# A change to a kernel

A Trainium2 kernel in raw Bass. Each change is traced through the code before it is run; then its result is given, and at the end why.

## The inputs

From the reference program:

~~~python
D_MODEL = 1024
BATCH = 1
SEQ = 512
DEPTH = 2
GRID_W = 64
CTX_LEN = 256
D_FF = 4 * D_MODEL
N_MOD = 6
MLA_HEADS = 8
QK_NOPE = 64
QK_ROPE = 32
QK_DIM = QK_NOPE + QK_ROPE
V_DIM = 64
MLA_WIDTH = MLA_HEADS * V_DIM
Q_LORA = 256
KV_LORA = 128
AXIS_DIM = QK_ROPE // 2
ROPE_THETA = 10000.0
Q_BLOCK = 128
SM_SCALE = 1.0 / math.sqrt(QK_DIM)
CONF_WIDTH = 256
CONF_K = 31
SC_WIDTH = 256
SC_K = 3
MIX_WIDTH = MLA_WIDTH + CONF_WIDTH + SC_WIDTH
Q_END = Q_LORA
KV_START = Q_END
KV_END = KV_START + KV_LORA
ROPE_END = KV_END + QK_ROPE
CONF_END = ROPE_END + 2 * CONF_WIDTH
IN_WIDTH = CONF_END + 3 * SC_WIDTH
EPS = 1e-6
DN_HEADS = 4
DN_DK = 128
DN_DV = 128
DN_CONV = 4
DN_CHUNK = 64
DN_WIDTH = DN_HEADS * DN_DV
POOL_WINDOWS = (2, 4, 8, 16)
POOL_GROUP = 128
POOL_WIDTH = POOL_GROUP * len(POOL_WINDOWS)
SA_HEADS = 4
SA_HEAD_DIM = 128
SA_WIDTH = SA_HEADS * SA_HEAD_DIM
IDX_HEADS = 4
IDX_DIM = 64
TOPK_MAX = 256
NORM_EPS = 1e-6
N_BRANCH = 3
BRANCH_WIDTH = 512
def setup_inputs(seed=0):
    out = dict(first_inputs(seed))
    for name, value in second_inputs(seed + 1).items():
        if name != "x":
            out[name + "_2"] = value
    return out
def setup_inputs(seed=0):
    import zlib
    import numpy as np
    out = dict(_drawn_inputs(seed))
    spreads = {}
    factors = {'g_q': 7.514,
     'conf_dw_b': 5.848,
     'conf_ln_g': 3.876,
     'conf_ln_b': 8.0,
     'norm_g_2': 3.262,
     'gate_b_2': 8.0,
     'dn_onorm_2': 8.0,
     'q_norm_2': 8.0,
     'k_norm_2': 8.0}
    for name, (base, spread) in spreads.items():
        noise = np.random.default_rng([zlib.crc32(name.encode()), seed]).standard_normal(out[name].shape)
        drawn = base * np.exp(spread * noise) if base else spread * noise
        out[name] = jnp.asarray(drawn.astype(out[name].dtype))
    for name, factor in factors.items():
        out[name] = (out[name] * factor).astype(out[name].dtype)
    return out
~~~

## The kernel

This version passes the check below. Parts that the changes do not touch are left out, as marked.

~~~python
import math
from contextlib import ExitStack
import numpy as np
import concourse.bass as bass
from concourse import mybir
L = 2
NH, QD = 8, 96
BIG = 1.0e30
SMALL = -3.0e38
MARK = -3.3e38
SM1 = 1.0 / math.sqrt(96.0)
SM2 = 128.0 ** -0.5
# ... lines 13 to 27 left out
        for key, cols in IN1[:1] if last_ctx else IN1:
# ... lines 29 to 54 left out
        for key in ("sm", "qa", "ka", "va", "za", "ub", "zb"):
# ... lines 56 to 60 left out
        for key in ("kc", "qc", "vc", "zc"):
# ... lines 62 to 130 left out
    def transpose(self, *a):
        COUNT[0] += 1
        return self.e.transpose(*a)
# ... lines 134 to 137 left out
class Engine:
    def __init__(self, eng, sem, chain, task):
        self.eng, self.sem, self.chain, self.seen, self.task = eng, sem, chain, {}, task
    def wait(self, *toks):
        for t in toks:
            if t is None:
                continue
            if isinstance(t, list):
                self.wait(*t)
                continue
            sem, value = t
            if self.seen.get(sem.name, 0) < value:
                self.seen[sem.name] = value
                self.eng.wait_ge(sem.h, value)
    def __call__(self, make, *waits):
        self.wait(*waits)
        if self.chain:
            self.wait(self.last())
        self.sem.n += 1
        make(self.eng).then_inc(self.sem.h, 1)
        self.task[0].lasts[self.sem.name] = (self.sem, self.sem.n)
        return (self.sem, self.sem.n)
    def quiet(self, make, *waits):
        self.wait(*waits)
        make(self.eng)
    def dma(self, make, sem, *waits):
        self.wait(*waits)
# ... lines 165 to 171 left out
        self.gb, self.small, self.st, self.lasts = banks, small, st, {}
class Scope:
    def __init__(self, arena, task):
        self.arena, self.task, self.held = arena, task, []
# ... lines 176 to 202 left out
def program(nc, a_wbig, a_wmod, a_x, a_ctx, a_cv, a_cols1, a_cols2, a_rows2, a_const, a_out, stop=None):
# ... lines 204 to 211 left out
    with ctx:
        names = [0]
        arena = Arena((nc.sbuf_base + 31) // 32 * 32, nc.sbuf_top // 32 * 32)
        task = [None]
# ... lines 216 to 218 left out
        def sb(shape, dt=f32, stack=None):
            names[0] += 1
            a, b, toks = arena.take(4 * int(np.prod(shape[1:])))
            (stack or whole).held.append((a, b))
            for e_ in (V, A, G, S):
                e_.wait(*toks)
            return nc.alloc_sbuf_tensor_at(f"t{names[0]}", shape, dt, offset=a)
        def sem(name):
            return Sem(ctx.enter_context(nc.semaphore(name)), name)
        V, A, G, P, S = (Engine(e, sem(n), n in ("s_v", "s_a", "s_g"), task) for e, n in ((nc.vector, "s_v"), (nc.scalar, "s_a"), (nc.gpsimd, "s_g"),
                                                        (nc.tensor, "s_p"), (nc.sync, "s_s")))
        P.eng = Px(P.eng)
        X = sb([128, 4, 1024])
        first = scope()
        XC = sb([128, 2, 1024], stack=first)
        AH, AL = sb([128, 8, 512], f32r), sb([128, 8, 512], f32r)
# ... lines 235 to 243 left out
        MODS = [sb([128, 48, 2], stack=first) for _ in range(L)]
        SA1S = [sb([128, 2, 8, 2], stack=first) for _ in range(L)]
        GPS = [sb([128, 2, 8, 2], stack=first) for _ in range(L)]
# ... lines 247 to 255 left out
        ident = con("ident")
# ... lines 257 to 262 left out
        task[0] = main
        def pair():
            sm = task[0].small
            n = next(n for n in sm if n % 2 == 0 and n + 1 in sm and not busy[n] and not busy[n + 1])
            sm.remove(n)
            sm.remove(n + 1)
            sm += [n, n + 1]
            busy[n] = busy[n + 1] = True
            return PS[:, 512 * n:512 * n + 1024], n, bfree[n] + bfree[n + 1]
        def free_pair(n, toks):
            for m in (n, n + 1):
                busy[m] = False
                bfree[m] = list(toks)
# ... lines 276 to 361 left out
        GAP = (8, 6, 4)
# ... lines 363 to 371 left out
        def gap(n):
            if task[0] is main:
                for _ in range(n):
                    next(fill["work"], None)
# ... lines 376 to 384 left out
        def gemm(key, mode, act, T, tiles, w, evac, ready):
            aH, aL = act
            nb = T // 128 if mode == "TM" else w // 128
            MARKS.append((key, COUNT[0]))
            GB, gfree = [BK[n] for n in task[0].gb], bfree
            for kh in range(tiles // 2):
                u = use(key)
                split(u)
                split(u + 1)
                if u + 2 < state["fetched"]:
                    split(u + 2)
                s, hi, lo, t1, t2 = split_of[u]
                hi3, lo3 = hi.rearrange("p (k n) -> p k n", k=2), lo.rearrange("p (k n) -> p k n", k=2)
                for k in range(2):
                    kk = 2 * kh + k
                    P.wait(t1, t2, ready[kk] if isinstance(ready, dict) else ready)
                    for b in range(nb):
                        if kk == 0:
                            P.wait(gfree[task[0].gb[b]])
                        for n, (wp, ap) in enumerate(((hi3, aH), (hi3, aL), (lo3, aH))):
                            if mode == "TM":
                                lhs, rhs = ap[:, kk, 128 * b:128 * b + 128], wp[:, k, :]
                                out = GB[b][:, 0:w]
                            else:
                                lhs, rhs = wp[:, k, 128 * b:128 * b + 128], ap[:, kk, 0:T]
                                out = GB[b][:, 0:T]
                            first, final = kk == 0 and n == 0, kk == tiles - 1 and n == 2
                            def mm(e, out=out, lhs=lhs, rhs=rhs, first=first, final=final):
                                return e.matmul(out, lhs, rhs, start=first, stop=final)
                            if n == 2 and (final or (k == 1 and b == nb - 1)):
                                tok = P(mm)
                            else:
                                P.quiet(mm)
                        if kk == tiles - 1:
                            gfree[task[0].gb[b]] = evac(b, GB[b], tok)
                        if b % 2:
                            tick()
                            if later and task[0] is main:
                                later.pop(0)()
                            yield
                w_free[s] = [tok]
            MARKS.append(("." + key, COUNT[0]))
            return tok
        def rstd(out, ss, n, inv, eps, *waits):
            t = V(lambda e: e.tensor_scalar(out, ss, inv, eps, ALU.mult, ALU.add), *waits)
            return G(lambda e: e.tensor_tensor(out, out, half[:, 0:n], ALU.pow), t)
        def sumsq(src, junk, out, *waits):
            return A(lambda e: e.activation(junk, src, ACT.Square, accum_out=out), *waits)
        t0 = G(lambda e: e.memset(half[:, :], -0.5))
        for e_ in (V, A, G, P):
            e_.wait(loaded)
        P.wait(t0)
        th = main.st[:, 0:16].rearrange("p (a b) -> p a b", a=8)
        t1 = A(lambda e: e.activation(th, SCV[:, :, :], ACT.Tanh, scale=0.5))
        t1 = V(lambda e: e.tensor_scalar(th, th, 0.5, 0.5, ALU.mult, ALU.add), t1)
        scv_ready = V(lambda e: e.tensor_tensor(SCV[:, :, :], SCV[:, :, :], th, ALU.mult), t1)
        def fence():
            toks = list(task[0].lasts.values())
            for e_ in (V, A, G, P):
                e_.wait(*toks)
        s_mod = [sem(f"s_mod{n}") for n in range(16)]
        modtok = {}
        def modulation(i, slots, lo, hi):
# ... lines 448 to 459 left out
            def turn(j, a):
                rw = rows[j % 2]
                B, bn, w0 = bank()
                P.wait(a, w0)
                used[j % 2] = P(lambda e: e.transpose(B[:, 0:2], rw[:, :], ident[0:2, 0:2]))
                t = A(lambda e: e.activation(MODS[i][:, j, :], B[:, 0:2], ACT.Identity, bias=bm[:, j:j + 1]),
# ... lines 466 to 471 left out
            for j in range(lo, hi):
                W, rw = ring[j % slots], rows[j % 2]
                B, bn, w0 = bank()
                P.wait(got[j], scv_ready, w0)
                for k in range(8):
                    def mm(e, k=k):
                        return e.matmul(B[0:2, 0:128], SCV[:, k, :], W[:, k, :], start=(k == 0), stop=(k == 7))
                    tok = P(mm) if k == 7 else P.quiet(mm)
                a = A(lambda e: e.activation(rw[:, :], B[0:2, 0:128], ACT.Copy), tok, used[j % 2])
# ... lines 481 to 489 left out
        def derived(i, j, t):
            out, m = modtok.setdefault(i, []), j // 24
            if j % 24 == 15:
                gp, sc_ = c1(("g_pre_mix", "g_pre_mlp")[m], i), MODS[i][:, 24 * m + 8:24 * m + 16, :]
                t = G(lambda e: e.tensor_scalar(SA1S[i][:, m, :, :], sc_, 1.0, None, ALU.add), t)
                out.append(G(lambda e: e.tensor_tensor(SA1S[i][:, m, :, :], SA1S[i][:, m, :, :],
                                                       gp.unsqueeze(2).to_broadcast([128, 8, 2]), ALU.mult), t))
            if j % 24 == 23:
                gq, gt = c1(("g_post_mix", "g_post_mlp")[m], i), MODS[i][:, 24 * m + 16:24 * m + 24, :]
                out.append(G(lambda e: e.tensor_tensor(GPS[i][:, m, :, :], gt,
                                                       gq.unsqueeze(2).to_broadcast([128, 8, 2]), ALU.mult), t))
        def first_modulation():
            sc = scope()
            W = [sb([128, 8, 128], stack=sc) for _ in range(16)]
            row = [sb([2, 512], stack=sc) for _ in range(2)]
# ... lines 505 to 514 left out
            for g in range(4):
                B, bn, w0 = bank()
                P.wait(scv_ready, w0)
                for j in range(4 * g, 4 * g + 4):
                    P.wait(got[j])
# ... lines 520 to 522 left out
                rw = row[g % 2]
                a = A(lambda e: e.activation(rw[:, :], B[0:2, :], ACT.Copy), tok, used[g % 2])
                free_bank(bn, a)
                B, bn, w0 = bank()
                P.wait(a, w0)
                for q in range(4):
                    used[g % 2] = P(lambda e: e.transpose(B[:, 2 * q:2 * q + 2], rw[:, 128 * q:128 * q + 128],
                                                          ident[0:2, 0:2]))
                t = V(lambda e: e.tensor_tensor(MODS[0][:, 4 * g:4 * g + 4, :],
                                                B[:, 0:8].rearrange("p (a b) -> p a b", b=2),
                                                bm[:, 4 * g:4 * g + 4].unsqueeze(2).to_broadcast([128, 4, 2]),
                                                ALU.add), used[g % 2])
                free_bank(bn, t)
                derived(0, 4 * g + 3, t)
            sc.close()
        def store_split(src, k, dst, tmp_free, *waits):
            h, l = dst
            t1 = V(lambda e: e.tensor_copy(h, src), *waits)
            t2 = G(lambda e: e.tensor_tensor(l, src, h.bitcast(f32), ALU.subtract), t1, *waits)
            return [t1, t2]
        def prep(x, nt, scale, shift, stk, afree):
            T = 128 * nt
            A.wait(afree)
            J, jn, w0 = pair()
            tk = None
            for t in range(nt):
                tk = sumsq(x[:, t, :], J[:, :], task[0].st[:, t:t + 1], w0 if t == 0 else None)
            free_pair(jn, [tk])
            r = task[0].st[:, 8:8 + nt]
            tr = rstd(r, task[0].st[:, 0:nt], nt, 1.0 / 1024, 1e-6, tk)
            gap(GAP[2])
            xn = [sb([128, nt, 128], stack=stk) for _ in range(2)]
# ... lines 555 to 575 stand in the diff
                    e1 = A(lambda e: e.activation(f[:, :], B[:, 0:T], ACT.Identity, bias=shift(k),
                                                  scale=scale(k)), tok, tfree[k % 2])
                free_bank(bn, e1)
                ready[k] = store_split(f[:, :], k, (AH[:, k, 0:T], AL[:, k, 0:T]), None, e1, afree)
                gap(k < GAP[0])
                tfree[k % 2] = ready[k]
            return ready
        def row_of(col, stk, *waits):
            row = sb([128, 1024], stack=stk)
            Q, qn, w0 = pair()
            P.wait(w0, *waits)
            P.wait(modtok[0], modtok.get(1))
            for j in range(8):
                tok = P(lambda e: e.matmul(Q[:, 128 * j:128 * j + 128],
                                           col[:, j:j + 1].to_broadcast([128, 128]), ident, start=True, stop=True))
# ... lines 591 to 608 stand in the diff
            a = V(lambda e: e.tensor_tensor(ta, p1, co, ALU.mult), *waits)
            b = V(lambda e: e.tensor_tensor(tb, p2, si, ALU.mult))
            c = G(lambda e: e.tensor_tensor(tc, p2, co, ALU.mult), *waits)
            d = G(lambda e: e.tensor_tensor(td, p1, si, ALU.mult))
            u = V(lambda e: e.tensor_tensor(d1, ta, tb, ALU.subtract), a, b, c, d)
            return [u, V(lambda e: e.tensor_tensor(d2, tc, td, ALU.add), c, d)]
        def transposes(out, srcs, waits):
            P.wait(*waits)
            for j, (o, s_) in enumerate(zip(out, srcs)):
                f = (lambda e, o=o, s_=s_: e.transpose(o, s_, ident))
                if j < len(srcs) - 1:
                    P.quiet(f)
                else:
                    return P(f)
        def attention1(qtm, ktm, Vb, nk, nt, Z8, stk, finish, aside):
# ... lines 624 to 626 left out
            PT = [sb([128, nk * 128], stack=stk) for _ in range(2)]
            sm = task[0].st
            free_h, free_p, free_t, free_s = [[], []], [None] * 3, [None] * 2, [None] * 3
            nh = (nk + 1) // 2 * 128
            was = task[0].small
            task[0].small = list(range(8))
            kq = {}
            def load_head(h, last):
                b = h % 2
                Q, qn, w0 = pair()
                tok = transposes([Q[0:96, 128 * t:128 * t + 128] for t in range(nt)],
                                 [qtm[:, t, 96 * h:96 * h + 96] for t in range(nt)], [w0])
                eq = A(lambda e: e.activation(QT[b][:, :], Q[0:96, 0:128 * nt], ACT.Copy), tok, free_h[b])
                got, at = [eq], eq
                for k0 in range(0, nk, 4):
# ... lines 642 to 648 left out
                    got.append(at)
                if h < 2:
                    for k0 in range(0, nk, 4):
# ... lines 652 to 656 left out
                        got.append(at)
                free_pair(qn, [at, eq])
                kq[h] = got
            def logits(u):
                h, t = divmod(u, nt)
                b, n, m = h % 2, u % 3, u % 2
                Q, qn, w0 = pair()
                P.wait(w0, kq[h])
# ... lines 665 to 670 left out
                mx, nm, rs, ri = (sm[:, 32 + 4 * n + j:33 + 4 * n + j] for j in range(4))
                a = V(lambda e: e.tensor_reduce(mx, lg, AX.XY, ALU.max), tok, free_s[n])
                a = V(lambda e: e.tensor_scalar(nm, mx, -SM1, None, ALU.mult), a)
                te = A(lambda e: e.activation(PP[m][:, :].rearrange("p (a n) -> p a n", a=2), lg, ACT.Exp,
                                              bias=nm, scale=SM1, accum_out=rs), a, free_p[m])
                return Q, qn, te, rs, ri
            def turned(u, job):
                Q, qn, te, rs, ri = job
                n, m = u % 3, u % 2
                tn = V(lambda e: e.reciprocal(ri, rs), te)
# ... lines 681 to 684 left out
                ev = [A(lambda e: e.activation(PT[m][:, 0:c], Q[:, 0:c], ACT.Copy), tok, free_t[m])]
                if nk > 4:
                    ev.append(V(lambda e: e.tensor_copy(PT[m][:, 512:128 * nk], Q[:, 512:128 * nk]), tok, free_t[m]))
                return Q, qn, ev, ri, tn
            def valued(u, job):
                Q, qn, ev, ri, tn = job
                h, t = divmod(u, nt)
                m = u % 2
                P.wait(ev)
# ... lines 694 to 700 left out
                free_pair(qn, [o] + ev)
                return o
            P.wait(A.last(), V.last(), G.last())
# ... lines 704 to 719 left out
            task[0].small = was
        def mix1(i, s, x, nt, Z8, qtm, ktm, Vb, zT, zsc, last_ctx):
            T = 128 * nt
            t_off = 0 if s else 2
            rope = not s
            sub = scope()
            ready = prep(x, nt, lambda k: SA1S[i][:, 0, k, s:s + 1], lambda k: MODS[i][:, k, s:s + 1], sub, modtok[i])
            z = Z8[:, 0:416 * nt].rearrange("p (t n) -> p t n", t=nt)
            zt = []
            def ev_z(b, B, tok):
                t = A(lambda e: e.activation(z[:, b, 0:416], B[:, 0:416], ACT.Copy), tok)
                zt.append(t)
                return [t]
            yield from gemm("zt", "TM", (AH, AL), T, 8, 416, ev_z, ready)
            sub.close()
            sub = scope()
            sub2 = scope()
            J = sb([128, 256], stack=sub2)
# ... lines 738 to 770 left out
            if not last_ctx:
# ... lines 772 to 808 left out
                def ev_sc(b, B, tok):
# ... lines 810 to 818 left out
                    for k in range(1, 3):
                        t = V(lambda e, k=k: e.scalar_tensor_tensor(S2[:, c, :], H2[:, c, k:k + T], W3[:, c, k:k + 1],
                                                                    S2[:, c, :], ALU.mult, ALU.add), t)
                    hs[b] = t
                    return [hs[b]]
                yield from gemm("sc", "FM", (AH, AL), T, 8, 512, ev_sc, ready)
# ... lines 825 to 827 left out
                adone = yield from gemm("sb", "FM", (AH, AL), T, 8, 256, ev_sb, ready)
            co = con("r1c").rearrange("p (t h c) -> p t h c", t=4, h=2)
            si = con("r1s").rearrange("p (t h c) -> p t h c", t=4, h=2)
            if not last_ctx:
                us = [use("wq"), use("wq")]
                Wq = [RAW[u % NR][:, 0:768].rearrange("p (k n) -> p k n", k=2) for u in us]
                for t in range(nt):
                    Q, qn, w0 = pair()
                    P.wait(parts[us[0]], parts[us[1]], w0, zr)
                    for hf in range(2):
                        for k in range(2):
                            tok = P(lambda e: e.matmul(Q[:, 512 * hf:512 * hf + 384], zT[:, k, 128 * t:128 * t + 128],
                                                       Wq[hf][:, k, :], start=(k == 0), stop=(k == 1)))
                    ev = A(lambda e: e.activation(qtm[:, t, :].rearrange("p (a n) -> p a n", a=2),
                                                  Q[:, :].rearrange("p (a n) -> p a n", a=2)[:, :, 0:384], ACT.Copy), tok)
                    free_pair(qn, [ev])
                    if rope:
                        v = qtm[:, t, :].rearrange("p (h n) -> p h n", h=8)[:, :, 64:96]
                        v = v.rearrange("p h (b a c) -> p h b a c", b=2, a=2)
                        rotate((v[:, :, :, 0, :], v[:, :, :, 1, :]), v[:, :, :, 0, :], v[:, :, :, 1, :],
                               co[:, t, :, :].unsqueeze(1).to_broadcast([128, 8, 2, 8]),
                               si[:, t, :, :].unsqueeze(1).to_broadcast([128, 8, 2, 8]),
                               [x_[:, :, :, :] for x_ in rt], [ev, V.last(), G.last()])
# ... lines 851 to 854 left out
            for t in range(nt):
                Q, qn, w0 = pair()
                P.wait(parts[u], w0, zr)
                for hf in range(2):
                    tok = P(lambda e: e.matmul(Q[:, 512 * hf:512 * hf + 512], zT[:, 2, 128 * t:128 * t + 128],
                                               RAW[u % NR][:, 512 * hf:512 * hf + 512], start=True, stop=True))
                q3 = Q[:, :].rearrange("p (h n) -> p h n", h=8)
                k3 = ktm[:, t_off + t, 0:512].rearrange("p (h n) -> p h n", h=8)
                e1 = A(lambda e: e.activation(k3, q3[:, :, 0:64], ACT.Copy), tok)
                e2 = V(lambda e: e.tensor_copy(Vb[:, t_off + t, :].rearrange("p (h n) -> p h n", h=8),
                                               q3[:, :, 64:128]), tok, e1)
                free_pair(qn, [e1, e2])
            release_raw(u, tok)
            if last_ctx:
                sub2.close()
                sub.close()
# ... lines 871 to 876 left out
            def put(src, c0, t, *waits):
# ... lines 878 to 881 left out
                h, l = (x_[:, c0:c0 + 4, 128 * t:128 * t + 128] for x_ in (AH, AL))
                a = V(lambda e: e.tensor_tensor(v, B.rearrange("p (c n) -> p c n", c=4),
                                                g_br[:, c0:c0 + 4].unsqueeze(2).to_broadcast([128, 4, 128]),
# ... lines 885 to 890 left out
            def conv_tail():
                free = []
                for t in range(nt):
                    ts, s_ = slice(128 * t, 128 * t + 128), cst[:, t, :]
# ... lines 895 to 897 left out
                    a = A(lambda e: e.activation(m1[:, :], B, ACT.Copy), tok, free)
# ... lines 899 to 903 left out
                    a = G(lambda e: e.tensor_scalar(s_[:, 8:9], s_[:, 7:8], 1e-6, None, ALU.add), a)
# ... lines 905 to 908 left out
                    a = G(lambda e: e.tensor_tensor(u, u, G_ln[:, 1, :], ALU.add), a)
                    yield
                    c = A(lambda e: e.activation(m2[:, :], u, ACT.Tanh, scale=0.5), a)
                    a = G(lambda e: e.tensor_scalar(m2[:, :], m2[:, :], 0.5, 0.5, ALU.mult, ALU.add), c)
                    a = G(lambda e: e.tensor_tensor(u, u, m2[:, :], ALU.mult), a)
                    yield
                    c = sumsq(u, m2[:, :], s_[:, 9:10], a)
                    c = sumsq(v, m2[:, :], s_[:, 10:11], c)
                    a = G(lambda e: e.tensor_scalar(s_[:, 11:13], s_[:, 9:11], 1.0 / 256, 1e-6, ALU.mult, ALU.add), c)
# ... lines 918 to 923 left out
            def finish(t, o):
                src = at[:, t, :]
                B, bn, w0 = bank()
                ss, rr_ = cst[:, t, 13:14], cst[:, t, 14:15]
                a = sumsq(src, B, ss, o, w0)
                free_bank(bn, a)
                a = G(lambda e: e.tensor_scalar(rr_, ss, 1.0 / 512, 1e-6, ALU.mult, ALU.add), a)
                a = G(lambda e: e.tensor_tensor(rr_, rr_, half[:, 0:1], ALU.pow), a)
                a = V(lambda e: e.tensor_scalar(src, src, rr_, None, ALU.mult), a)
                put(src, 0, t, a)
            end_fill()
            asub = scope()
            at = Z8[:, 0:512 * nt].rearrange("p (t n) -> p t n", t=nt)
            tail = conv_tail()
            yield from attention1(qtm, ktm, Vb, 2 if s else 6, nt, at, asub, finish, tail)
            run(tail)
# ... lines 940 to 964 stand in the diff
            for g in range(4):
                done = {}
                for hf in range(2):
                    def ev(b, B, tok, hf=hf):
                        kk = 4 * hf + b
                        q = r[kk % 3]
                        a = A(lambda e: e.activation(q[:, :], B[:, 0:T], ACT.Relu), tok, rfree[kk % 3])
                        c = V(lambda e: e.tensor_tensor(q[:, :], q[:, :], q[:, :], ALU.mult), a)
                        done[kk] = store_split(q[:, :], kk, (BH[:, kk, :], BL[:, kk, :]), None, c, bfree)
                        rfree[kk % 3] = done[kk]
                        return [a]
                    yield from gemm("w1", "FM", (AH, AL), T, 8, 512, ev, ready)
                for hf in range(2):
                    def ev(b, B, tok, hf=hf, g=g):
                        y = Y[:, b, 512 * hf:512 * hf + 512]
                        if g == 0:
# ... lines 981 to 991 stand in the diff
            for i in range(L):
                B, bn, w0 = bank()
                P.wait(w0)
                for j, name in enumerate(("conf_ln_g", "conf_ln_b")):
                    for c in range(2):
                        col = c1(name, i)[:, c:c + 1].to_broadcast([128, 128])
                        tok = P(lambda e: e.matmul(B[:, 256 * j + 128 * c:256 * j + 128 * c + 128], col, ident,
                                                   start=True, stop=True))
                t = A(lambda e: e.activation(LN[i][:, :, :].rearrange("p a b -> p (a b)"), B[:, :], ACT.Copy), tok)
                free_bank(bn, t)
        def block1():
# ... lines 1003 to 1006 left out
            for e_ in (V, A, G):
                e_.wait((s_in, s_in.n))
            ln_rows()
            start_fill(modulation(0, 4, 16, 24), 0.25)
            for i in range(L):
# ... lines 1012 to 1014 left out
                own = scope()
                Z8 = sb([128, 1024], stack=own)
                qtm = sb([128, 2, 768], stack=own)
                zsc = scope()
                zT = sb([128, 3, 256], stack=zsc)
                if i == 0:
                    ready = yield from mix1(i, 1, XC, 2, Z8, qtm, ktm, Vb, zT, zsc, False)
                    sub = scope()
# ... lines 1023 to 1030 stand in the diff
                zsc.close()
                own.close()
                if i == 0:
                        own = scope()
                Z8 = sb([128, 2048], stack=own)
                qtm = sb([128, 4, 768], stack=own)
                zsc = scope()
                zT = sb([128, 3, 512], stack=zsc)
                ready = yield from mix1(i, 0, X, 4, Z8, qtm, ktm, Vb, zT, zsc, False)
                own.close()
                stk.close()
                stk = scope()
                y = sb([128, 4, 1024], stack=stk)
# ... lines 1044 to 1051 stand in the diff
                if i == 0:
                    fill["rate"] = MR
                    yield from mlp(i, 1, XC, 2)
                yield from mlp(i, 0, X, 4)
                end_fill()
                if stop == f"mlp{i}":
                    return
        def silu_psum(dst, B, tok, *waits):
            a = A(lambda e: e.activation(dst, B, ACT.Tanh, scale=0.5), tok, *waits)
            b = G(lambda e: e.tensor_scalar(dst, dst, 0.5, 0.5, ALU.mult, ALU.add), a)
            return V(lambda e: e.tensor_tensor(dst, B, dst, ALU.mult), b)
        hgb = []
        def gates(i, n, hf, GT, gt, ready, gfree_):
            bt = hgb[i][:, :]
            def ev_g(b, B, tok):
                c = A(lambda e: e.activation(GT[:, b, :], B, ACT.Tanh, scale=0.5,
                                             bias=bt[:, 8 * n + 4 * hf + b:8 * n + 4 * hf + b + 1]), tok,
                      gfree_.get(b))
                gt[b] = G(lambda e: e.tensor_scalar(GT[:, b, :], GT[:, b, :], 0.5, 0.5, ALU.mult, ALU.add), c)
                return [c]
            yield from gemm("gate", "FM", (AH, AL), 512, 8, 512, ev_g, ready)
        def branch(first, hf, GT, gt, M, Y, yready, mt):
            gf = {}
            def ev_b(b, B, tok):
                m = M[:, 4 * hf + b, :]
                if first:
                    gf[b] = mt[4 * hf + b] = V(lambda e: e.tensor_tensor(m, B, GT[:, b, :], ALU.mult), tok, gt[b])
                    return [gf[b]]
                a = V(lambda e: e.tensor_tensor(GT[:, b, :], B, GT[:, b, :], ALU.mult), tok, gt[b])
                gf[b] = mt[4 * hf + b] = V(lambda e: e.tensor_tensor(m, m, GT[:, b, :], ALU.add), a, mt[4 * hf + b])
                return [a]
            yield from gemm("br", "FM", Y, 512, 4, 512, ev_b, yready)
            return gf
        def delta_in(i, F, ready):
            sub = scope()
            U = sb([128, 4, 515], stack=sub)
# ... lines 1088 to 1092 left out
            tmp, tfree = [sb([128, 512], stack=sub) for _ in range(2)], [None, None]
            for n, key in enumerate(("qa", "ka", "va")):
                def ev(b, B, tok, n=n):
                    a = A(lambda e: e.activation(U[:, b, 3:515], B[:, :], ACT.Copy), tok, ufree[b])
# ... lines 1097 to 1102 left out
                def conv(n, b, a):
                    f, w = F[n][:, b, :], cw[:, 4 * n + b, :]
                    t = V(lambda e: e.tensor_scalar(f, U[:, b, 0:512], w[:, 0:1], None, ALU.mult), a, tz)
                    for k in range(1, 4):
                        t = V(lambda e, k=k: e.scalar_tensor_tensor(f, U[:, b, k:k + 512], w[:, k:k + 1], f,
                                                                    ALU.mult, ALU.add), t)
                    ufree[b] = t
                def silu(n, b):
                    f, q = F[n][:, b, :], tmp[b % 2][:, :]
                    c = A(lambda e: e.activation(q, f, ACT.Tanh, scale=0.5), ufree[b], tfree[b % 2])
                    t = G(lambda e: e.tensor_scalar(q, q, 0.5, 0.5, ALU.mult, ALU.add), c)
                    tfree[b % 2] = V(lambda e: e.tensor_tensor(f, f, q, ALU.mult), t)
                yield from gemm(key, "FM", (AH, AL), 512, 8, 512, ev, ready)
            flush()
            sub.close()
        def delta(i, F, SM, SZ, za):
# ... lines 1119 to 1125 left out
            tbe = V(lambda e: e.tensor_scalar(be[:, :, :], be[:, :, :], 0.5, 0.5, ALU.mult, ALU.add), a)
            t = V(lambda e: e.tensor_tensor(gg[:, :, :], SM[:, :, 4:8],
                                            r2("dt_bias_2", i).unsqueeze(1).to_broadcast([128, 4, 4]), ALU.add))
# ... lines 1129 to 1133 left out
            t = V(lambda e: e.scalar_tensor_tensor(gg[:, :, :], gg[:, :, :], 0.0, gt[:, :, :], ALU.max, ALU.add), c)
            t = V(lambda e: e.tensor_tensor(gg[:, :, :], gg[:, :, :],
                                            ea[:, :].unsqueeze(1).to_broadcast([128, 4, 4]), ALU.mult), t)
# ... lines 1137 to 1144 left out
            def bc(col):
                return col.unsqueeze(2).to_broadcast([128, 4, 128])
            def mask(ap):
                return ap.unsqueeze(1).to_broadcast([128, 4, 128])
            def mm4(o, lhs, rhs, *waits):
                P.wait(*waits)
                for h in range(4):
                    def mm(e, h=h):
                        return e.matmul(o[:, 128 * h:128 * h + 128], lhs[:, h, :], rhs[:, h, :], start=True, stop=True)
                    tok = P(mm) if h == 3 else P.quiet(mm)
                return tok
            def turn4(o, src, *waits):
                return transposes([o[:, 128 * h:128 * h + 128] for h in range(4)], [src[:, h, :] for h in range(4)],
                                  list(waits))
            def rstd_g(out, ss, inv, *waits):
                t = G(lambda e: e.tensor_scalar(out, ss, inv, 1e-6, ALU.mult, ALU.add), *waits)
# ... lines 1161 to 1165 left out
            def chunk(n, D, s_):
                cs = slice(128 * n, 128 * n + 128)
                qT, kT, vb = (F[j][:, :, cs] for j in range(3))
                kn, T, Lm, LT, AT, TT, X = (D[j] for j in range(7))
                GR = T
                prev = list(task[0].lasts.values())
# ... lines 1172 to 1188 left out
                P.wait(w0)
# ... lines 1190 to 1247 left out
                for s in range(1, 7):
# ... lines 1249 to 1257 left out
                    def mmh(o, lhs, rhs, odd, *waits):
                        P.wait(*waits)
# ... lines 1260 to 1303 left out
                P.wait(w0, tqg, tv, tAT)
# ... lines 1305 to 1328 left out
            def lane(ns):
                D = [h4(sb([128, 512], stack=stk)[:, :]) for _ in range(7)]
# ... lines 1331 to 1338 left out
        def pooling(i, SZ, ready):
# ... lines 1340 to 1347 left out
            def ev(b, B, tok):
# ... lines 1349 to 1382 left out
        def sparse_in(i, SM, SZ, KT, QT, VV, IQ, IK, wi, ready, ya):
            sub = scope()
# ... lines 1385 to 1390 left out
            def heads(key, TM, gname):
# ... lines 1392 to 1394 left out
                def ev(b, B, tok):
# ... lines 1396 to 1404 left out
                def squares(b, a):
                    ss, rr_ = sm[:, 4 * b:4 * b + 4], sm[:, 16 + 4 * b:20 + 4 * b]
# ... lines 1407 to 1411 left out
                def scaled(b):
                    tm = TM[:, b, :].rearrange("p (h n) -> p h n", h=4)
                    rr_ = sm[:, 16 + 4 * b:20 + 4 * b]
                    a = V(lambda e: e.tensor_tensor(tm, tm, rr_.unsqueeze(2).to_broadcast([128, 4, 128]), ALU.mult),
                          got[b])
                    sqf[1 + b] = a
                    got[b] = V(lambda e: e.tensor_tensor(tm, tm, g, ALU.mult), a)
# ... lines 1419 to 1461 left out
        def sparse(i, SZ, KT, QT, VV, IQ, IK, wi, out):
# ... lines 1463 to 1468 left out
            PP, PT = sb([128, 2, 512], stack=stk), sb([128, 2, 512], stack=stk)
# ... lines 1470 to 1472 left out
            def select(t):
                nk, sc, bias = 128 * (t + 1), scs[0], biases[t % 2]
                cs = slice(128 * t, 128 * t + 128)
# ... lines 1476 to 1501 left out
            def attend(t):
                nk, bias = 128 * (t + 1), biases[t % 2]
                cs = slice(128 * t, 128 * t + 128)
                for hp in range(2):
# ... lines 1506 to 1511 left out
                    mx, nm, rs, ri = (sm[:, 16 + 2 * j:18 + 2 * j] for j in range(4))
# ... lines 1513 to 1516 left out
                    a = V(lambda e: e.tensor_reduce(mx, PP[:, :, 0:nk], AX.X, ALU.max), a)
                    a = G(lambda e: e.tensor_scalar(nm, mx, -SM2, None, ALU.mult), a)
                    for j in range(2):
                        te = A(lambda e: e.activation(PP[:, j, 0:nk], PP[:, j, 0:nk], ACT.Exp, bias=nm[:, j:j + 1],
                                                      scale=SM2, accum_out=rs[:, j:j + 1]), a)
                    yield
                    tr = V(lambda e: e.reciprocal(ri, rs), te)
                    for j in range(2):
# ... lines 1525 to 1527 left out
                        e_ = A(lambda e: e.activation(PT[:, j, 0:nk], B[:, 0:nk], ACT.Copy), tk, free["t"])
# ... lines 1529 to 1532 left out
                    P.wait(w0, e_)
# ... lines 1534 to 1539 left out
                    a = V(lambda e: e.tensor_tensor(O[:, 256 * hp:256 * hp + 256].rearrange("p (h n) -> p h n", h=2),
                                                    B[:, 0:256].rearrange("p (h n) -> p h n", h=2),
                                                    ri.unsqueeze(2).to_broadcast([128, 2, 128]), ALU.mult),
                          tk, tr, free["o"])
# ... lines 1544 to 1548 left out
                ty = V(lambda e: e.tensor_tensor(SZ[:, :, cs], B.rearrange("p (h n) -> p h n", h=4), SZ[:, :, cs],
                                                 ALU.mult), free["o"])
                free_bank(bn, ty)
                out.append(ty)
# ... lines 1553 to 1563 left out
        def to_branch(SZ, Y, waits):
            return {c: store_split(SZ[:, c, :], c, (Y[0][:, c, :], Y[1][:, c, :]), None, waits) for c in range(4)}
        def block2():
            first.close()
            for i in range(L):
                hgb.append(sb([128, 24]))
                t = V(lambda e: e.tensor_scalar(hgb[i][:, :], c2("gate_b_2", i), 0.5, None, ALU.mult))
                A.wait(t)
            for i in range(L):
# ... lines 1573 to 1578 left out
                sub = scope()
                ready = prep(X, 4, lambda k: c2("norm_g_2", i)[:, k:k + 1], None, sub, [])
                def ev_s(b, B, tok):
                    return [A(lambda e: e.activation(SM[:, b, :], B[:, 0:332], ACT.Copy), tok)]
                yield from gemm("sm", "TM", (AH, AL), 512, 8, 332, ev_s, ready)
                sub.close()
# ... lines 1585 to 1588 left out
                def pool_part():
                    def ev_za(b, B, tok):
                        za.append(silu_psum(SZ[:, b, :], B, tok))
                        return [za[-1]]
                    yield from gemm("za", "FM", (AH, AL), 512, 8, 512, ev_za, ready)
                    sub, zsc = scope(), scope()
                    SZ1 = sb([128, 4, 512], stack=zsc)
                    pt = yield from pooling(i, SZ1, ready)
                    Y = [sb([128, 4, 512], f32r, sub) for _ in range(2)]
                    yr = to_branch(SZ1, Y, list(pt.values()))
                    zsc.close()
                    GT = sb([128, 4, 512], stack=sub)
                    gf = {}
                    for hf in range(2):
                        gt = {}
                        yield from gates(i, 1, hf, GT, gt, ready, gf)
                        gf = yield from branch(True, hf, GT, gt, M, Y, yr, mt)
                    sub.close()
# ... lines 1607 to 1614 left out
                yield from sparse_in(i, SM, SZ, KT, QT, VV, IQ, IK, wi[:, :, :], ready, list(yra.values()))
# ... lines 1616 to 1619 left out
                def gate_part():
                    sub = scope()
                    GT = sb([128, 4, 512], stack=sub)
                    gf = {}
                    for hf in range(2):
                        gt = {}
                        yield from gates(i, 0, hf, GT, gt, ready, gf)
                        gf = yield from branch(False, hf, GT, gt, M, YA, yra, mt)
                    sub.close()
                    ysc.close()
                    for hf in range(2):
                        g2[hf] = (sb([128, 4, 512], stack=gsc), {})
                        yield from gates(i, 2, hf, g2[hf][0], g2[hf][1], ready, {})
                both(gate_part(), sparse(i, SZ, KT, QT, VV, IQ, IK, wi[:, :, :], yc), R2_)
                asc.close()
                Y = [sb([128, 4, 512], f32r, gsc) for _ in range(2)]
                yr = to_branch(SZ, Y, yc)
                for hf in range(2):
                    yield from branch(False, hf, g2[hf][0], g2[hf][1], M, Y, yr, mt)
                mr = {k: store_split(M[:, k, :], k, (AH[:, k, :], AL[:, k, :]), None, mt[k], P.last())
                      for k in range(8)}
                gsc.close()
                for hf in range(2):
                    def ev(b, B, tok):
                        xs = X[:, b, 512 * hf:512 * hf + 512]
                        return [V(lambda e: e.tensor_tensor(xs, xs, B, ALU.add), tok)]
                    yield from gemm("wout", "TM", (AH, AL), 512, 8, 512, ev, mr)
                base.close()
                if stop == f"l{i}":
                    return
        R1, R2_, MR, LATE = 0.6, 0.4, 0.1, 0
        if stop != "b2only":
            run(block1())
        else:
            load_rest()
            for e_ in (V, A, G):
                e_.wait((s_in, s_in.n))
# ... lines 1657 to 1660 left out
        if stop is None or stop[0] in "bl":
# ... lines 1662 to 1664 left out
        S.wait(V.last(), A.last(), G.last(), P.last())
        t = S.dma(lambda e: e.dma_start(a_out.rearrange("b (t p) d -> p (b t) d", p=128), X[:, :, :]), s_out)
        S.wait(t)
        for p in s_raw:
            if p.n:
                S.wait((p, p.n))
def pack(inputs):
    a = {k: np.asarray(v) for k, v in inputs.items()}
    def unit(u):
        _, name, index, row, tiles, cols = u
# ... lines 1675 to 1677 left out
        m = np.concatenate([m[row:row + 128 * tiles, c0:c1] for c0, c1 in cols], axis=1)
# ... lines 1679 to 1701 left out
def kernel(**inputs):
# ... lines 1703 to 1706 left out
    args = [nc.dram_tensor(k, v.shape, mybir.dt.from_np(v.dtype), kind="ExternalInput").ap()
            for k, v in arrays.items()]
    args.append(nc.dram_tensor("out_0", (1, 512, 1024), mybir.dt.float32, kind="ExternalOutput").ap())
# ... lines 1710 to 1712 left out
~~~

## The check

Each version is built for the chip and then run in the instruction-level simulator with its race detector on. The run must end, and the outputs must be finite and agree with the reference within bounds. A version can fail by a data race, a semaphore race, a deadlock, NaN or inf, wrong values, a read of memory that it has not written, or a refusal by the build. The simulator fills memory that was never written with NaN and refuses most reads of bytes that still belong to an earlier tile.

## Change 1, to the kernel above

~~~diff
--- before.py
+++ after.py
@@ -555,21 +555,20 @@
             tm = [sb([128, T], stack=stk) for _ in range(2)]
             xfree, tfree = [None, None], [[], []]
             ready = {}
+            xt = {}
+            def scaled(k):
+                y = xn[k % 2]
+                xt[k] = V(lambda e: e.tensor_tensor(y[:, :, :], x[:, :, 128 * k:128 * k + 128],
+                                                    r.unsqueeze(2).to_broadcast([128, nt, 128]), ALU.mult),
+                          tr, xfree[k % 2])
+            scaled(0)
             for k in range(8):
                 y, f = xn[k % 2], tm[k % 2]
-                a = V(lambda e: e.tensor_tensor(y[:, :, :], x[:, :, 128 * k:128 * k + 128],
-                                                r.unsqueeze(2).to_broadcast([128, nt, 128]), ALU.mult),
-                      tr, xfree[k % 2])
                 B, bn, w0 = bank()
-                P.wait(a, w0)
-                for t in range(nt):
-                    def tp(e, t=t):
-                        return e.transpose(B[:, 128 * t:128 * t + 128], y[:, t, :], ident)
-                    if t < nt - 1:
-                        P.quiet(tp)
-                    else:
-                        tok = P(tp)
-                xfree[k % 2] = tok
+                tok = xfree[k % 2] = transposes([B[:, 128 * t:128 * t + 128] for t in range(nt)],
+                                                [y[:, t, :] for t in range(nt)], [xt[k], w0])
+                if k < 7:
+                    scaled(k + 1)
                 if shift is None:
                     e1 = A(lambda e: e.activation(f[:, :], B[:, 0:T], ACT.Copy, scale=scale(k)), tok, tfree[k % 2])
                 else:
@@ -591,18 +590,21 @@
             t = A(lambda e: e.activation(row[:, :], Q[:, :], ACT.Copy), tok)
             free_pair(qn, [t])
             return row, t
-        def residual(x, y, nt, row, trow, stk, ready):
-            J, jn, w0 = pair()
+        rs = sb([128, 16], stack=first)
+        def residual(x, y, nt, row, trow, halves):
+            gap(GAP[1])
+            ss = rs[:, 0:2 * nt].rearrange("p (t h) -> p t h", h=2)
+            r = rs[:, 8:8 + nt]
+            a = V(lambda e: e.tensor_tensor(r, ss[:, :, 0], ss[:, :, 1], ALU.add), halves)
+            tr = rstd(r, r, nt, 1.0 / 1024, 1e-6, a)
             for t in range(nt):
-                tk = sumsq(y[:, t, :], J[:, :], task[0].st[:, t:t + 1], w0 if t == 0 else None, ready)
-            free_pair(jn, [tk])
-            gap(GAP[1])
-            r = task[0].st[:, 8:8 + nt]
-            tr = rstd(r, task[0].st[:, 0:nt], nt, 1.0 / 1024, 1e-6, tk)
-            for t in range(nt):
-                a = V(lambda e: e.scalar_tensor_tensor(y[:, t, :], y[:, t, :], r[:, t:t + 1], row[:, :],
-                                                       ALU.mult, ALU.mult), tr, trow)
-                V(lambda e: e.tensor_tensor(x[:, t, :], x[:, t, :], y[:, t, :], ALU.add), a)
+                if row is None:
+                    V(lambda e: e.scalar_tensor_tensor(x[:, t, :], y[:, t, :], r[:, t:t + 1], x[:, t, :],
+                                                       ALU.mult, ALU.add), tr)
+                else:
+                    a = V(lambda e: e.scalar_tensor_tensor(y[:, t, :], y[:, t, :], r[:, t:t + 1], row[:, :],
+                                                           ALU.mult, ALU.mult), tr, trow)
+                    V(lambda e: e.tensor_tensor(x[:, t, :], x[:, t, :], y[:, t, :], ALU.add), a)
         def rotate(dst, p1, p2, co, si, tmp, waits):
             d1, d2 = dst
             ta, tb, tc, td = tmp
@@ -940,25 +942,24 @@
             asub.close()
             sub.close()
             return {k: done[k // 4 * 4] for k in range(8)}
-        def project(key, nt, y, ready, act=None):
+        def project(key, nt, y, ready, row, trow):
             yt = []
             for hf in range(2):
                 def ev(b, B, tok):
-                    if b % 2:
-                        t = A(lambda e: e.activation(y[:, b, 512 * hf:512 * hf + 512], B[:, :], ACT.Copy), tok)
-                    else:
-                        t = V(lambda e: e.tensor_copy(y[:, b, 512 * hf:512 * hf + 512], B[:, :]), tok)
-                    yt.append(t)
-                    return [t]
-                yield from gemm(key, "TM", act or (AH, AL), 128 * nt, 8, 512, ev, ready)
+                    cs = slice(512 * hf, 512 * hf + 512)
+                    t = V(lambda e: e.tensor_tensor(y[:, b, cs], B[:, :], row[:, cs], ALU.mult), tok, trow)
+                    a = A(lambda e: e.activation(B[:, :], B[:, :], ACT.Square,
+                                                 accum_out=rs[:, 2 * b + hf:2 * b + hf + 1]), t)
+                    yt.extend([t, a])
+                    return [t, a]
+                yield from gemm(key, "TM", (AH, AL), 128 * nt, 8, 512, ev, ready)
             return yt
         def mlp(i, s, x, nt):
             T = 128 * nt
             stk = scope()
-            row, trow = row_of(GPS[i][:, 1, :, s], stk)
+            ready = prep(x, nt, lambda k: SA1S[i][:, 1, k, s:s + 1], lambda k: MODS[i][:, 24 + k, s:s + 1], stk, modtok[i])
             BH, BL = sb([128, 8, T], f32r, stk), sb([128, 8, T], f32r, stk)
             Y = sb([128, nt, 1024], stack=stk)
-            ready = prep(x, nt, lambda k: SA1S[i][:, 1, k, s:s + 1], lambda k: MODS[i][:, 24 + k, s:s + 1], stk, modtok[i])
             r = [sb([128, T], stack=stk) for _ in range(3)]
             rfree = [None] * 3
             bfree, cnt = None, 0
@@ -981,11 +982,17 @@
                             ytok[(b, hf)] = V(lambda e: e.tensor_copy(y, B[:, :]), tok)
                         else:
                             ytok[(b, hf)] = V(lambda e: e.tensor_tensor(y, B[:, :], y, ALU.add), tok, ytok[(b, hf)])
-                        return [ytok[(b, hf)]]
+                        t = ytok[(b, hf)]
+                        if g == 3:
+                            ytok[(b, hf)] = A(lambda e: e.activation(B[:, :], y, ACT.Square,
+                                                                     accum_out=rs[:, 2 * b + hf:2 * b + hf + 1]), t)
+                        return [t, ytok[(b, hf)]]
                     if g == 0 and hf == 0:
                         ytok = {}
                     bfree = yield from gemm("w2", "TM", (BH, BL), T, 8, 512, ev, done)
-            residual(x, Y, nt, row, trow, stk, list(ytok.values()))
+                if g == 0:
+                    row, trow = row_of(GPS[i][:, 1, :, s], stk)
+            residual(x, Y, nt, row, trow, list(ytok.values()))
             stk.close()
         LN = [sb([128, 2, 256], stack=first) for _ in range(L)]
         def ln_rows():
@@ -1023,8 +1030,8 @@
                     y = sb([128, 2, 1024], stack=sub)
                     row, trow = row_of(GPS[i][:, 0, :, 1], sub)
                     start_fill(modulation(0, 4, 24, 48), 0.2)
-                    yt = yield from project("wo", 2, y, ready)
-                    residual(XC, y, 2, row, trow, sub, yt)
+                    yt = yield from project("wo", 2, y, ready, row, trow)
+                    residual(XC, y, 2, None, None, yt)
                     sub.close()
                 else:
                     yield from mix1(i, 1, XC, 2, Z8, qtm, ktm, Vb, zT, zsc, True)
@@ -1044,8 +1051,8 @@
                 row, trow = row_of(GPS[i][:, 0, :, 0], stk)
                 if i == 0:
                     start_fill(modulation(1, 6, 0, 48), 0.0)
-                yt = yield from project("wo", 4, y, ready)
-                residual(X, y, 4, row, trow, stk, yt)
+                yt = yield from project("wo", 4, y, ready, row, trow)
+                residual(X, y, 4, None, None, yt)
                 stk.close()
                 if stop == f"mix{i}":
                     return
~~~

### Trace

1. Hunks in order.
- `prep`: the scaling of `x` moves into `scaled(k)`, issued one k ahead. It touches `xn[0..1]`, `xt`, `xfree` and the small banks, and uses `transposes`.
- `residual`: the Square pass, its `pair()` and `task[0].st` go. A new `rs` [128,16] in `first` holds half-row sums in columns 0:2nt and r in 8:8+nt. There is a branch for `row is None`.
- `project`: V multiplies B by `row` into y, then A squares B in place with accumulation into `rs`.
- `mlp`: `row_of` leaves the head, `prep` becomes the first call after `scope()`, and `row_of` comes after g=0. At g=3, A squares y into B with accumulation into `rs`.
- `block1`: the `project` and `residual` calls follow the new signatures.

2. `scaled` in `prep`. Before the loop, `scaled(0)` writes xn[0]. At k=0, P waits `xt[0], w0`, transposes, sets `xfree[0]`, and `scaled(1)` writes xn[1] with `xfree[1]` None. At k=1, `scaled(2)` writes xn[0] after `xfree[0]`, which is the token of transposes 0. At k=6, `scaled(7)` waits `xfree[1]` from k=5. At k=7 nothing is issued. Could xn be overwritten while P reads it? No, since `xfree` carries the last transpose's token, and the Trainium skill on the tensor engine states that matmuls complete in program order. The `y` inside `scaled` is its own local, so the loop's `y` is untouched.

3. `rs` layout. With nt=4, `2 * b + hf` covers 0..7 and r is 8..11. With nt=2 the sums are 0..3 and r is 8..9. The view `(t h)` puts the halves of t at 2t and 2t+1, which matches. Every column is written before the sum: `halves` holds all eight A tokens in `project` (`yt.extend([t, a])`), and in `mlp` each `ytok[(b, hf)]` becomes the A token at g=3. `rs` lives in `first`, closed only at the start of `block2`, and `residual` is used only in `block1`.

4. Reuse of `rs`. Can a later A accumulator write overtake a residual's V read of the sums? The A instruction waits `t`, a V evacuation issued after that residual. V is built with `chain` true, so each V instruction waits for the previous V token, and `t` implies the reads are done. For r, V writes it, G raises it after `t`, and the multiplies wait `tr`. The next V write is later on the chained V. Nothing is open here.

5. In-place Square in PSUM. V reads B with `tok`; A then reads and writes B after `t`; `gfree` receives `[t, a]`, so P reuses the bank only after both. At g=3 in `mlp`, A reads y after `t` and writes B after V has read it; the return is again both tokens. These are fp32 writes by ScalarE to PSUM, which are legal. V has only one PSUM input in `B * row`.

6. Arithmetic. The old factor was y·r·row with r from raw y. The new y already holds raw·row, and the squares come from raw B. `row is None` gives x = y·r + x, the same value. In `mlp`, y stays raw, the squares are of raw y, and row is applied at the end. These agree.

7. `row_of` after g=0. `pair()` needs a free small pair; no bank of this task is held between gemms, and the old `residual` took one in the same sort of place. The Q writes wait `w0`, and the row's A write follows the waits inside `sb`. `trow` reaches V in `residual`. The same buffers are held in `stk` as before, and only 64 bytes are added.

8. `prep` moved to the head of `mlp`. What orders its first read of x? The issue order is `stk = scope()`, `A.wait(afree)`, `J, jn, w0 = pair()`, then `sumsq(x[:, t, :], J[:, :], ..., w0 if t == 0 else None)`. `sumsq` runs on A. The waits are `afree = modtok[i]`, the bank tokens `w0`, and A's own chain. None is a token of the V instruction that wrote x.

9. The old head had `row_of` first, whose `sb([128, 1024])` runs `e_.wait(*toks)` for V, A, G, S on the tokens of the memory it takes. `xn` and `tm` are also allocated with `sb`, but only after the sumsq loop. So in the new head A passes through no allocation before reading x.

10. Which call exposes this? For i=0, `mlp(0, 1, XC, 2)` reads XC, whose residual came before the whole image `mix1`. In that, A waits on many later V tokens (`tfree` in prep, for example), so it is closed. `mlp(0, 0, X, 4)` reads X, written before the context `mlp`, where A again waited on later V tokens. Closed too.

11. For i=1 the order is `residual(X, y, 4, None, None, yt)`, `stk.close()`, then `mlp(1, 0, X, 4)` at once. The residual issues on V the half sum and rstd's multiply-add, then G's pow, then four V instructions writing X[:, 0..3, :], with their tokens discarded. The last A instruction before it is the last `project` Square, which waits only its evacuation `t`. Next on A is the sumsq of X[:, 0, :].

12. Could the other waits imply V's end? `modtok[1]` holds G tokens from `derived`, appended by the modulation fill started during i=0 and ended by `end_fill()` before i=1. `w0` is older than `project`: the row's A copy or attention. The new residual takes no bank. All these precede the four V writes, and `residual`'s `gap` adds no wait on V. The body of `Scope.close` is left out; the printed `sb` shows freed tokens being waited for at the next take, and the printed close call passes no engine.

13. A is therefore free once its last Square ends, while V still has the half sum, the multiply-add, a round trip to G and four 1024-element passes to do. The overview page of the Trainium skill says engines run in parallel and are ordered only by semaphores. X[:, 0, :] is read by A and written by V with nothing between them. The same holds for t=1..3, since A does not wait for V's tokens before these Squares.

14. Weighing. Steps 2 to 7 leave no fault. Step 11 gives an unordered read and write of X in SBUF, in layer 1, on every schedule. Stale sums would only change values later; the race detector should meet the access first. The forecast is a data race on X between V's residual writes and A's Square at the head of `mlp(1, 0, X, 4)`. The remaining doubt is the unprinted `close`.

Verdict before the run: it fails with a data race (chance of passing: 12 in 100).

### Result

The version failed with a data race.

~~~text
RaceCondition: Single-core race (core 0)
WRITE(t1_49) without proper synchronization with prior op READ(t1_49) which is Activation instruction #861, but this WRITE is only synchronized with Activation instructions through #860.
Prior Instruction I-16963 : ACT Activation wait:S[s_a]>=860 out=[dt.float32@ps_set+2048:[[4096, 128], [1, 1024]], dt.float32@t26_74_set:[[64, 128], [1, 1]]] in=[dt.float32@t1_49_set:[[4096, 128], [1, 1024]], 0, 1, 0] func=ActivationFunctionType.Square  update:S[s_a]++1
Current Instruction I-16955 : DVE TensorScalarPtr wait:S[s_v]>=1154 out=[dt.float32@t1_49_set:[[4096, 128], [1, 1024]]] in=[dt.float32@t196_16549_set:[[4096, 128], [1, 1024]], dt.float32@t28_90_set+8:[[16, 128], [1, 1]], dt.float32@t1_49_set:[[4096, 128], [1, 1024]]] op0=AluOpType.mult reverse0=False op1=AluOpType.add reverse1=False apply_transpose=False is_tensor_scalar_addr=False is_scalar_tensor_tensor=True is_tensor_tensor_scan=False negate_second_output=False  update:S[s_v]++1
~~~

## Trying a fix

Steps 11 and 13 found this: t1 is X, the write of `r` column 8 is `residual`'s `row is None` line, and Activation #861 is `prep`'s first Square in `mlp(1, 0, X, 4)`, one past the #860 that `halves` covers. `prep` must make A wait for V.

~~~diff
--- before.py
+++ after.py
@@ -543,5 +543,5 @@
         def prep(x, nt, scale, shift, stk, afree):
             T = 128 * nt
-            A.wait(afree)
+            A.wait(afree, V.last())
             J, jn, w0 = pair()
             tk = None
~~~

V's instructions are chained, so V's last token when `prep` starts covers all four writes of X, and every Square there follows them on A. The wait names only already issued work, so it adds no cycle, and it takes no memory. A hidden second fault remains possible, in the new use of `rs`, the in-place Square in PSUM or the moved `row_of`, but their tokens hold on recount. Chance of passing: 88 in 100.

The patched version passed the check.

The pass confirms that A needed V's writes of X before `prep`; the patched version was not run on a chip. The patch cures the fault but over-orders: `A.wait(afree, V.last())` makes the first Square wait for V's update of X[:, 3, :], although it reads only X[:, 0, :], and puts such a wait into every `prep` call. Per-t tokens from `residual` would be narrower. One wording is false: "the write of `r` column 8". That line writes X and reads `r`, whose first column is column 8 of `rs`. The try also rests on the left-out body of `last`: that `V.last()` names V's newest token is inferred from its use in `__call__`, and the pass agrees with it.

## Why change 1 failed

The Trainium skill's architecture overview gives the rule: engines run in parallel and only semaphores order them. Previously `row`, `BH`/`BL` and `Y` were allocated before `prep`, and the waits in `sb`, likely on tokens recorded by `stk.close()`, held A back; the body of `close` is left out. A chip would be harmed: Square may read X before the residual is added, giving a wrong `rstd`.

The trace in hindsight. Step 11 decided it, with steps 8 and 9 listing A's waits and the lost allocation. One small slip: step 11 says the last Square "waits only its evacuation `t`", but A is chained, so it also waits for the previous A token through `self.wait(self.last())`. That adds no order against the later V writes. Step 12 rested on the left-out body of `close`, and step 7 on an unprinted bank state ("the same sort of place"). The failing run settles the doubt about `close`: closing the scope puts no sufficient wait on A. The patched version keeps the in-place Square in PSUM, the `rs` layout and the late `row_of`, so the check accepts them.

To carry over. When a change moves a first read ahead of buffer allocations, or drops them, check whether the waits inside the allocator were the only order between that read and another engine's write whose token is discarded.
